# A change to a kernel

A Trainium2 kernel in raw Bass. Each change is traced through the code before it is run; then its result is given, and at the end why.

## The inputs

From the reference program:

~~~python
D_MODEL = 1024
BATCH = 1
SEQ = 256
DEPTH = 1
CTX_LEN = 256
GRID_W = 64
A_HEADS = 4
A_DK = 128
A_DV = 128
A_KW = A_HEADS * A_DK
A_VW = A_HEADS * A_DV
A_CHUNK = 64
B_GROUPS = 4
B_GW = 128
B_W = B_GROUPS * B_GW
B_CHUNK = 2 * GRID_W
D_FF = -(-8 * D_MODEL // (3 * 256)) * 256
N_MOD = 6
EPS = 1e-6
CTX_STATE_COLS = 2 * A_KW + A_VW
SPLIT_IDX = (A_KW, 2 * A_KW, 2 * A_KW + A_VW, 3 * A_KW + A_VW, 3 * A_KW + 2 * A_VW,
             3 * A_KW + 2 * A_VW + B_W, 3 * A_KW + 2 * A_VW + 2 * B_W,
             3 * A_KW + 2 * A_VW + 2 * B_W + D_MODEL)
IN_COLS = 3 * A_KW + 2 * A_VW + 2 * B_W + 2 * D_MODEL
DEPTH_2 = 2
GLA_HEADS = 4
GLA_DK = 128
GLA_DV = 256
GLA_GATE_RANK = 16
GLA_GATE_TAU = 16.0
GLA_CHUNK = 64
GLA_PROJ = GLA_HEADS * (2 * GLA_DK + 2 * GLA_DV) + GLA_GATE_RANK
SWA_HEADS = 16
SWA_KV_HEADS = 4
SWA_GROUP = SWA_HEADS // SWA_KV_HEADS
SWA_HEAD_DIM = 64
SWA_WINDOW = 128
SWA_BLOCK = 128
ROT_DIM = SWA_HEAD_DIM // 4
ROPE_THETA = 500000.0
def setup_inputs(seed=0):
    out = dict(first_inputs(seed))
    for name, value in second_inputs(seed + 1).items():
        if name != "x":
            out[name + "_2"] = value
    return out
def setup_inputs(seed=0):
    import zlib
    import numpy as np
    out = dict(_drawn_inputs(seed))
    spreads = {}
    factors = {'ctx': 6.684,
     'c_ctx': 8.0,
     'b_mod': 3.808,
     'g_norm_a': 3.344,
     'ln_v_g': 5.54,
     'ln_v_b': 8.0,
     'b_s': 3.652,
     'norm_g_2': 3.778,
     'gla_b_g2_2': 4.394,
     'gla_norm_g_2': 7.933,
     'kv_mod_b_2': 6.692,
     'kv_norm_g_2': 8.0,
     'swa_sinks_2': 64.0,
     'final_norm_g_2': 8.841}
    for name, (base, spread) in spreads.items():
        noise = np.random.default_rng([zlib.crc32(name.encode()), seed]).standard_normal(out[name].shape)
        drawn = base * np.exp(spread * noise) if base else spread * noise
        out[name] = __import__('jax').numpy.asarray(drawn.astype(out[name].dtype))
    for name, factor in factors.items():
        out[name] = (out[name] * factor).astype(out[name].dtype)
    return out
~~~

## The kernel

This version passes the check below. Parts that the changes do not touch are left out, as marked.

~~~python
from contextlib import ExitStack
import numpy as np
from concourse import bass, mybir
D, T, P, KT = 1024, 256, 128, 8
FF = 2816
FT = FF // P
HEADS, CHUNK, NCH = 4, 64, 4
RING = 4
SLOT = 2048
EXPERTS, PH, TOPK = 16384, 8, 16
EPS = 1e-6
PAIRS = EXPERTS // (2 * P)
# ... lines 13 to 30 left out
        self.sems = sems
# ... lines 32 to 68 left out
def build(nc, a, out):
    f32, u32, i32 = mybir.dt.float32, mybir.dt.uint32, mybir.dt.int32
    ALU, ACT, AX = mybir.AluOpType, mybir.ActivationFunctionType, mybir.AxisListType
    MUL, ADD, SUB = ALU.mult, ALU.add, ALU.subtract
    ctx = ExitStack()
    with ctx:
# ... lines 75 to 107 left out
        def slot(n):
            return ring[:, n % RING, :]
# ... lines 110 to 123 left out
        NAMES = (["consts_in", "x_in", "ctx_in", "mix_in", "sub_in", "wgl_in", "pos_in", "wg2_in", "cact", "act_step", "dve_step",
# ... lines 125 to 131 left out
                  "mod_row", "mod_cols", "att_sfree", "hs", "vvar", "vstd", "modulated", "wexp", "cums", "zln", "up_hi", "up_lo", "h_lo", "hf_hi", "hf_lo", "wd_hi", "wd_lo", "down", "x_new", "xstd", "mod_in0", "mod_in1"]
                 + [f"loaded{i}" for i in range(RING)])
        sems = {n: ctx.enter_context(nc.semaphore(n)) for n in NAMES}
# ... lines 135 to 143 left out
        M2 = cut([("hf", FT * T), ("sil", 1024)])
        after_m2 = FT * T + 1024
        hf_split = nc.alloc_sbuf_tensor_at("hf_split", [P, 2, FT, T], f32r, offset=arena_at + 4 * after_m2)
        wd_split = nc.alloc_sbuf_tensor_at("wd_split", [P, 2, 2, SLOT], f32r, offset=arena_at + 4 * (after_m2 + 2 * FT * T))
# ... lines 148 to 185 left out
        SECTIONS = ([(a["w_mod"], 8, "mod_acc", 1)]
# ... lines 187 to 194 left out
                    + [(a["w_up"], 2, "up_lo", 1), (a["mod_w0"], 1, "mod_acc", 1)] * (FT // 2)
                    + [(a["w_down"], 2, "rows", 1), (a["mod_w0"], 1, "mod_acc", 1)] * DOWN_MODS
                    + [(a["w_down"], FT // 2 - 2 * DOWN_MODS, "rows", 1)]
# ... lines 198 to 204 left out
        UP, DOWN, n = [], [], 0
        for dram, panels, signal, _ in SECTIONS:
            if dram is a["w_up"]:
                UP += range(n, n + panels)
# ... lines 209 to 218 left out
        for _, panels, signal, per in SECTIONS:
            projs += panels * (2 if signal in ("up_lo", "q_lo") else per * (signal == "proj")) + 2 * PAIRS * (signal is None)
# ... lines 221 to 250 left out
        def _(sync):
# ... lines 252 to 257 left out
            total = {"proj": 0, "mod_acc": 0, "rows": 0, "up_lo": 0, "q_lo": 0}
            at = {}
            def load(src):
# ... lines 261 to 263 left out
                sync.dma_start(slot(n), src).then_inc(sems[f"loaded{n % RING}"], 16)
# ... lines 265 to 269 left out
            for dram, panels, signal, per in SECTIONS:
                if signal is not None:
                    k0 = at.get(id(dram), 0)
                    at[id(dram)] = k0 + panels
                    for k in range(panels):
                        total[signal] += per
                        if signal in ("up_lo", "q_lo"):
# ... lines 277 to 324 left out
        def _(pe):
# ... lines 326 to 328 left out
            def next_panel():
# ... lines 330 to 332 left out
                return slot(n)
# ... lines 334 to 396 left out
                        last.then_inc(sems["proj"], 1)
# ... lines 398 to 404 left out
                        last.then_inc(sems["proj"], 1)
# ... lines 406 to 414 left out
            def lin_scores(m, h, dirs):
                for d in range(dirs):
                    qi, ki = kt(m[f"qi{d}"], 4), kt(m[f"ki{d}"], 4)
                    for c in range(NCH):
                        tt, hf = c // 2, c % 2
                        s = slice(c * CHUNK, (c + 1) * CHUNK)
# ... lines 421 to 424 left out
            def lin_states(m, h, dirs, E, vcols, behind):
                for d in range(dirs):
# ... lines 427 to 429 left out
                    for r in range(3):
                        c = r if d == 0 else NCH - 1 - r
                        tt, hf = c // 2, c % 2
                        rows = slice(CHUNK * hf, CHUNK * hf + CHUNK)
# ... lines 434 to 483 left out
            def peer(l):
# ... lines 485 to 492 left out
                def keys(h, back):
                    pe.wait_ge(*e.tile_out(back + 1))
                    pe.wait_ge(*e.tile_out(back))
                    for tt in range(2):
                        bank = rank_bank(2 * h + tt)
                        for half in range(2):
                            last = mm(bank[:, half * P:(half + 1) * P], qT[:, 2 * h + half, tt * P:(tt + 1) * P],
                                      subT[:, half, :], start=True, stop=True)
# ... lines 501 to 517 left out
                    last.then_inc(sems["proj"], 1)
# ... lines 519 to 539 left out
                            last.then_inc(sems["proj"], 1)
# ... lines 541 to 629 left out
            def x_tiles(n):
                for _ in range(n):
# ... lines 632 to 636 left out
                    for k in range(KT):
                        half = slice(m % 2 * P, m % 2 * P + P)
                        if m // 2 in (6, 7):
                            last = mm(bank[:, 0:2 * P], Hx[:, k, half], w[:, k, :], start=(k == 0), stop=(k == KT - 1))
                        else:
                            last = mm(bank[:, 0:T], w[:, k, half], Hx[:, k, :], start=(k == 0), stop=(k == KT - 1))
                    last.then_inc(sems["proj"], 1)
# ... lines 644 to 714 left out
            def up(p):
                w = wd_split[:, p % 2, :, :].rearrange("p s (k c) -> p s k c", k=KT)
# ... lines 717 to 726 left out
                        last.then_inc(sems["proj"], 1)
                pe.wait_ge(sems["up_hi"], 2 * p + 2)
                if p == 0:
                    pe.wait_ge(sems["up_lo"], 1)
# ... lines 731 to 735 left out
                else:
                    for j in range(2):
                        part(j, 0, 0, True, False)
                        part(j, 0, 1, False, False)
                        if j == 0:
                            pe.wait_ge(sems["up_lo"], p + 1)
# ... lines 742 to 744 left out
            for n in range(FT // 2):
# ... lines 746 to 748 left out
            def down(n, j, d, a_, b_):
                w = wd_split[:, n % 2, a_, :].rearrange("p (j d) -> p j d", j=2)
                return mm(BK[d // 2][:, d % 2 * T:(d % 2 + 1) * T], w[:, j, d * P:(d + 1) * P], hf_split[:, b_, 2 * n + j, :],
                          start=(n == j == a_ == b_ == 0 and d % 2 == 0), stop=(n == FT // 2 - 1 and j == 1 and a_ == 1),
                          skip_group_check=True)
            for n in range(FT // 2 - 1):
# ... lines 755 to 767 left out
            pe.wait_ge(sems["hf_lo"], FT // 2)
            pe.wait_ge(sems["wd_hi"], FT)
            pe.wait_ge(sems["wd_lo"], FT)
            for d in range(KT):
                for j in range(2):
                    for a_, b_ in ((0, 0), (0, 1), (1, 0)):
                        last = down(FT // 2 - 1, j, d, a_, b_)
# ... lines 775 to 811 left out
                    last.then_inc(sems["proj"], 1)
# ... lines 813 to 848 left out
                last.then_inc(sems["proj"], 1)
# ... lines 850 to 863 left out
                last.then_inc(sems["proj"], 1)
# ... lines 865 to 876 left out
            def att_scores(h):
                g, r = h // 4, slice(64 * (h % 2), 64 * (h % 2) + 64)
# ... lines 879 to 919 left out
        def _(act):
# ... lines 921 to 964 left out
            def peer(l, scale_col, shift):
                def hi_q(h):
                    m = QUERY[l][h]
                    act.wait_ge(sems[f"loaded{m % RING}"], 16 * (m // RING + 1 + (PAIRS * l if m % RING < 2 else 0)))
                    for j in range(2):
                        half = slice(j * D, (j + 1) * D)
                        A(q_split[:, h % 2, 0, half], slot(m)[:, half], ACT.Copy).then_inc(sems["q_hi"], 1)
# ... lines 972 to 1037 left out
                        act.wait_ge(sems["proj"], done + b - 1)
# ... lines 1039 to 1068 left out
                for b in range(2, 4):
                    act.wait_ge(sems["rows" if b % 2 else "w_free0"], (FT // 2 if b % 2 else 0) + PAIRS * l + 1)
                    hi_v(b, b)
                act.wait_ge(sems["mixed"], MIXED * (l + 1))
                with act.Fori(0, PAIRS // 2 - 1) as i:
                    e.loop(i, {"loaded0": 16, "loaded1": 16})
                    for b in range(4, 8):
                        act.wait_ge(sems["rows" if b % 2 else "w_free0"],
                                    i * 2 + ((FT // 2 if b % 2 else 0) + PAIRS * l + b // 2))
# ... lines 1078 to 1176 left out
            e.tiles("proj", 16)
            def hi_up(p):
                m = UP[p]
                act.wait_ge(sems[f"loaded{m % RING}"], 16 * (m // RING + 1))
                for j in range(2):
                    half = slice(j * D, (j + 1) * D)
                    A(wd_split[:, p % 2, 0, half], slot(m)[:, half], ACT.Copy).then_inc(sems["up_hi"], 1)
# ... lines 1184 to 1192 left out
            hf = kt(M2["hf"], FT)
            def hf_hi(n):
                A(hf_split[:, 0, 2 * n:2 * n + 2, :], hf[:, 2 * n:2 * n + 2, :], ACT.Copy).then_inc(sems["hf_hi"], 1)
            def hi_down(n):
                m = DOWN[n]
                act.wait_ge(sems[f"loaded{m % RING}"], 16 * (m // RING + 1))
                for j in range(2):
                    half = slice(j * D, (j + 1) * D)
                    A(wd_split[:, n % 2, 0, half], slot(m)[:, half], ACT.Copy).then_inc(sems["wd_hi"], 1)
            for n in range(FT // 2):
                for j in range(2):
                    evac("proj", sil[:, n % 2, j, :], ACT.Silu)
                if n + 1 < FT // 2:
# ... lines 1206 to 1211 left out
                e.tiles("proj", 2)
                act.wait_ge(sems["proj"], e.seen["proj"])
                if n + 1 < FT // 2:
# ... lines 1215 to 1218 left out
            hf_hi(FT // 2 - 2)
            act.wait_ge(*e.tile_out(1))
            hf_hi(FT // 2 - 1)
            for n in range(2, FT // 2):
                act.wait_ge(sems["rows"], n - 1)
                hi_down(n)
            e.skip("rows", FT // 2)
# ... lines 1226 to 1230 left out
            A(nrm[:, 1, :], nrm[:, 1, :], ACT.Sqrt, scale=1.0 / D).then_inc(sems["std"], 1)
# ... lines 1232 to 1340 left out
        def _(dve):
# ... lines 1342 to 1393 left out
            def norm(src, dst, g, shift):
                dve.wait_ge(sems["ms"], e.more("ms"))
                TS(nrm[:, 0, :], BK[7][:, 0:T], 1.0 / D, EPS, MUL, ADD).then_inc(sems["var"], 1)
# ... lines 1397 to 1405 left out
            def residual(name, gate, mods_behind=(), also={}):
                for k in range(KT):
                    bank, free = ring_tile(name)
                    STT(xT[:, k, :], bank[:, 0:T], modc[:, gate + k:gate + k + 1], xT[:, k, :], MUL, ADD).then_inc(free, 1)
                    if k in mods_behind:
                        used(1)
                        mod_between(1, 16)
                    if k in also:
                        also[k]()
                dve.wait_ge(*e.tile_out())
            lins = [0, 0]
            def lin(m, dirs, E, root_buf, dv, s0, last_steps):
                sc = m["sc"].rearrange("p (b q n) -> p b q n", b=2, q=4)
                oT = kt(m["oT"], 4 * E)
                for h in range(HEADS):
# ... lines 1421 to 1423 left out
                    for d in range(dirs):
                        for hf in range(2):
                            rows, cols = slice(64 * hf, 64 * hf + 64), slice(64 * hf, 64 * hf + 64)
# ... lines 1427 to 1479 left out
            def peer(l):
                make_gain(0, 32, V("norm_g_2")[:, (2 * l + 1) * 8:(2 * l + 2) * 8])
                norm(xT, hP, gain[:, 0, :], True)
                for k in range(KT):
                    dve.wait_ge(sems["h"], H_PEER[l] * KT + k + 1)
                    STT(h_split[:, 1, k, :], hP[:, k, :], modc[:, 24 + k:25 + k], h_split[:, 0, k, :].bitcast(f32), ADD, SUB
# ... lines 1486 to 1513 left out
                def pick(h, tt):
# ... lines 1515 to 1517 left out
                    rows = [(bank[:, half * P:(half + 1) * P], s2[:, half * P:(half + 1) * P],
                             topv[:, tt, h, half, :], topi[:, tt, h, half, :]) for half in range(2)]
# ... lines 1520 to 1522 left out
                def rank(tt, name, k):
# ... lines 1524 to 1540 left out
                    elif name == "place":
# ... lines 1542 to 1544 left out
                        TT(cv, cv, M5["sm"][:, 0:8].unsqueeze(2).broadcast_to([P, 8, 16]), SUB).then_inc(sems["peer_sm"], 1)
# ... lines 1546 to 1552 left out
                    elif name == "where":
                        half, part = k // 3, k % 3
                        e4 = M5["eq"].rearrange("p (h k a) -> p h k a", h=8, k=16)
                        if part == 0:
                            ins = TT(eq, M5["cbf" if half else "caf"].unsqueeze(2).broadcast_to([P, P, 16]), iota16, ALU.is_equal)
                        elif part == 1:
                            ins = TT(e4, e4, topif[:, :, half, :].unsqueeze(2).broadcast_to([P, 8, 16, 16]), MUL)
                        else:
                            ins = dve.tensor_reduce(sel[:, tt, half, :], eq, AX.X, ADD)
# ... lines 1562 to 1571 left out
                def lo(r, j, view):
                    dve.wait_ge(sems["hi"], e.more("hi"))
                    TT(t_split[:, 1 - j, 1, :].rearrange("p (k c) -> p k c", k=KT), ring[:, r, :].rearrange(view, k=KT, j=2)[:, j],
                       t_split[:, 1 - j, 0, :].rearrange("p (k c) -> p k c", k=KT).bitcast(f32), SUB).then_inc(sems["split"], 1)
# ... lines 1576 to 1595 left out
                def value_lo(b, at):
                    dve.wait_ge(sems["w_hi"], e.more("w_hi"))
                    TT(w_split[:, b % 2, 1, :], arena[:, bass.ds(at * T, T)], w_split[:, b % 2, 0, :].bitcast(f32), SUB
# ... lines 1599 to 1607 left out
                e.tiles("proj", 16)
# ... lines 1609 to 1614 left out
                        e.tiles("proj", 1)
# ... lines 1616 to 1671 left out
                residual("turn", 40)
            dve.wait_ge(sems["consts_in"], e.more("consts_in", 32))
            g = V("lb_gamma").rearrange("p (l n) -> p l n", l=2)
            TT(lbs[:, 0, :], g[:, 0, :], g[:, 1, :], SUB).then_inc(sems["lb"], 1)
# ... lines 1676 to 1679 left out
            for root in (macc[:, 0, :], nrm[:, 0, :]):
                dve.wait_ge(sems["ms"], e.more("ms"))
                TS(root, BK[7][:, 0:T], 1.0 / D, EPS, MUL, ADD).then_inc(sems["var"], 1)
# ... lines 1683 to 1714 left out
            def exponents(d):
# ... lines 1716 to 1721 left out
                TT(chunks(M1["tB"]), last, x4, SUB).then_inc(sems["expo"], 1)
# ... lines 1723 to 1725 left out
            e.tiles("proj", 4)
# ... lines 1727 to 1734 left out
            e.tiles("proj", 4)
# ... lines 1736 to 1756 left out
            def ctx_states(d):
                dve.wait_ge(sems["s0"], e.more("s0"))
                dve.tensor_copy(S0[:, d, :, :], BK[3 + 4 * (1 - d)][:, :].rearrange("p (h n) -> p h n", h=4)).then_inc(sems["s0_in"], 1)
            e.tiles("proj", 8)
            for _ in range(4):
                e.tiles("turn", 1)
                e.tiles("proj", 1)
            dve.wait_ge(*e.tile_out())
            for d in range(2):
                TT(M1[f"qi{d}"], M1[f"qi{d}"], M1["q"], MUL)
                ins = TT(M1[f"qd{d}"], M1[f"qd{d}"], M1["q"], MUL)
            ins.then_inc(sems["lin_in"], 1)
            ctx_states(0)
            used(1)
            mod_between(1, 0)
            used(1)
            mod_between(1, 0)
            mod_out(16, 32, V("b_mod")[:, 16:48])
            dve.memset(M1["sc"], 0.0).then_inc(sems["dve_step"], 1)
            dve.wait_ge(sems["dve_step"], e.stepped())
            ctx_states(1)
            for _ in range(4):
                e.tiles("turn", 1)
                e.tiles("proj", 1)
            e.tiles("proj", 4 + 4)
            e.tiles("turn", 6)
            v_out = e.tile_out()
            e.tiles("proj", 4 + 8)
            e.tiles("turn", 2)
            lin(M1, 2, 1, M1["tB"], P, lambda d, h: S0[:, d, h, :], normed)
            dve.wait_ge(*v_out)
            vS1 = M1["vS"].rearrange("p (t n) -> p t n", t=2)
            stat = M1["stat"]
            for tt in range(2):
                dve.bn_stats(stat[:, 0:6], vS1[:, tt, :]).then_inc(sems["dve_step"], 1)
                dve.wait_ge(sems["dve_step"], e.stepped())
                dve.bn_aggr(stat[:, 6 + 2 * tt:8 + 2 * tt], stat[:, 0:6]).then_inc(sems["dve_step"], 1)
                dve.wait_ge(sems["dve_step"], e.stepped())
            TS(stat[:, 12:14], stat[:, 7:10:2], EPS, None, ADD).then_inc(sems["vvar"], 1)
            dve.wait_ge(sems["vstd"], e.more("vstd"))
            dve.reciprocal(stat[:, 14:16], stat[:, 12:14]).then_inc(sems["dve_step"], 1)
            dve.wait_ge(sems["dve_step"], e.stepped())
            for tt in range(2):
                TS(vS1[:, tt, :], vS1[:, tt, :], stat[:, 6 + 2 * tt:7 + 2 * tt], stat[:, 14 + tt:15 + tt], SUB, MUL).then_inc(sems["dve_step"], 1)
                dve.wait_ge(sems["dve_step"], e.stepped())
                TT(vS1[:, tt, :], vS1[:, tt, :], M1["ln_v_g"], MUL).then_inc(sems["dve_step"], 1)
                dve.wait_ge(sems["dve_step"], e.stepped())
                ins = TT(vS1[:, tt, :], vS1[:, tt, :], M1["ln_v_b"], ADD)
            ins.then_inc(sems["vln"], 1)
            u4 = kt(M1["u"], 4)
            for g in range(4):
                bank, free = ring_tile("turn")
                bs = M1["b_s"][:, g * P:(g + 1) * P].unsqueeze(1).broadcast_to([P, 2, P])
                TT(macc[:, 2, :].rearrange("p (t n) -> p t n", t=2), bank[:, 0:T].rearrange("p (t n) -> p t n", t=2), bs, ADD
                   ).then_inc(free, 1)
                dve.wait_ge(*e.tile_out())
                ins = TT(u4[:, g, :], u4[:, g, :], macc[:, 2, :], MUL)
                if g < 3:
                    ins.then_inc(sems["dve_step"], 1)
                    dve.wait_ge(sems["dve_step"], e.stepped())
            ins.then_inc(sems["sgu"], 1)
            e.tiles("proj", 4)
            used(10)
            for _ in range(2):
                used(1)
                mod_between(1, 16)
            mg, sgb = kt(M1["fg0"], 8), Hc
            for k in range(KT):
                bank, free = ring_tile("proj")
                TT(mg[:, k, :], bank[:, 0:T], ctxT[:, k, :], MUL).then_inc(free, 1)
                if k % 4 == 3:
                    used(1)
                    mod_between(1, 16)
            for k in range(KT):
                bank, free = ring_tile("proj")
                TT(sgb[:, k, :], bank[:, 0:T], sgb[:, k, :], MUL).then_inc(free, 1)
                dve.wait_ge(*e.tile_out())
                ins = TT(mg[:, k, :], mg[:, k, :], sgb[:, k, :], ADD)
                if k == KT - 1:
                    ins.then_inc(sems["merged"], 1)
# ... lines 1837 to 1849 stand in the diff
            for k in range(KT):
                dve.wait_ge(sems["h"], 2 * KT + k + 1)
                STT(h_split[:, 1, k, :], hT2[:, k, :], modc[:, 24 + k:25 + k], h_split[:, 0, k, :].bitcast(f32), ADD, SUB
                    ).then_inc(sems["h_lo"], 1)
            hf = kt(M2["hf"], FT)
            sil = M2["sil"].rearrange("p (b j t) -> p b j t", b=2, j=2)
            def hf_lo(n):
                dve.wait_ge(sems["hf_hi"], n + 1)
                part = slice(2 * n, 2 * n + 2)
                TT(hf_split[:, 1, part, :], hf[:, part, :], hf_split[:, 0, part, :].bitcast(f32), SUB).then_inc(sems["hf_lo"], 1)
            def lo_down(n):
                for j in range(2):
                    half = slice(j * D, (j + 1) * D)
                    dve.wait_ge(sems["wd_hi"], 2 * n + j + 1)
                    TT(wd_split[:, n % 2, 1, half], slot(DOWN[n])[:, half], wd_split[:, n % 2, 0, half].bitcast(f32), SUB
                       ).then_inc(sems["wd_lo"], 1)
            for n in range(FT // 2):
# ... lines 1867 to 1875 stand in the diff
                    bank, free = ring_tile("proj")
# ... lines 1877 to 1885 stand in the diff
            for n in range(2, FT // 2):
                if n % 2 == 0:
                    used(2)
                    mod_between(1, 16)
                lo_down(n)
            used(FT // 2 - 2 * DOWN_MODS)
            for k in range(KT):
                if k % 2 == 0:
                    dve.wait_ge(*((sems["down"], k // 2 + 1) if k < 6 else (sems["rows"], FT // 2)))
                STT(xT[:, k, :], BK[k // 2][:, k % 2 * T:(k % 2 + 1) * T], modc[:, 40 + k:41 + k], xT[:, k, :], MUL, ADD
                    ).then_inc(sems["x_new"], 1)
            dve.wait_ge(sems["x_new"], KT)
            mod_out(0, 48, V("mod_b_2")[:, 0:48])
            STT(gain[:, 0, :], modc[:, 8:16], 1.0, V("norm_g_2")[:, 0:8], ADD, MUL).then_inc(sems["modulated"], 1)
            dve.wait_ge(sems["modulated"], 1)
            TT(gain[:, 0, :], gain[:, 0, :], V("g_final"), MUL).then_inc(sems["dve_step"], 1)
            dve.wait_ge(sems["dve_step"], e.stepped())
            dve.wait_ge(sems["ms"], e.more("ms"))
            TS(nrm[:, 0, :], BK[7][:, 0:T], 1.0 / D, EPS, MUL, ADD).then_inc(sems["dve_step"], 1)
            dve.wait_ge(sems["dve_step"], e.stepped())
            STT(nrm[:, 1, :], nrm[:, 0, :], float(EPS * D), BK[7][:, T:2 * T], MUL, ADD).then_inc(sems["var"], 1)
            dve.wait_ge(sems["std"], e.more("std"))
            dve.reciprocal(macc[:, 2, :], nrm[:, 1, :]).then_inc(sems["dve_step"], 1)
            dve.wait_ge(sems["dve_step"], e.stepped())
            for k in range(KT):
                STT(hT[:, k, :], xT[:, k, :], gain[:, 0, k:k + 1], macc[:, 2, :], MUL, MUL).then_inc(sems["hs"], 1)
            dve.wait_ge(sems["xstd"], 1)
            dve.reciprocal(nrm[:, 0, :], nrm[:, 0, :]).then_inc(sems["dve_step"], 1)
            dve.wait_ge(sems["dve_step"], e.stepped())
            for k in range(KT):
                ins = STT(xT[:, k, :], xT[:, k, :], V("g_final")[:, k:k + 1], nrm[:, 0, :], MUL, MUL)
            ins.then_inc(sems["dve_step"], 1)
            dve.wait_ge(sems["dve_step"], e.stepped())
            e.tiles("turn", 5)
            dve.wait_ge(sems["zln"], e.more("zln"))
            STT(M3["cum0"], M3["zA"], 0.0, M3["zB"], ALU.min, SUB).then_inc(sems["dve_step"], 1)
            dve.wait_ge(sems["dve_step"], e.stepped())
            c4 = kt(M3["cum0"], 4)
            for h in range(4):
                ins = dve.tensor_tensor_scan(c4[:, h, :], C("scan_g"), c4[:, h, :], 0.0, MUL, ADD)
            ins.then_inc(sems["dve_step"], 1)
            dve.wait_ge(sems["dve_step"], e.stepped())
            x4 = chunks(M3["cum0"])
            TT(chunks(M3["tA"]), x4[:, :, :, CHUNK - 1:CHUNK].broadcast_to([P, 4, NCH, CHUNK]), x4, SUB).then_inc(sems["expo"], 1)
            dve.memset(M3["sc"], 0.0).then_inc(sems["dve_step"], 1)
            dve.wait_ge(sems["dve_step"], e.stepped())
            for n in range(4):
                used(1)
                mod_between(1, 16)
            e.tiles("proj", 8)
            dve.wait_ge(*e.tile_out())
            dve.wait_ge(sems["exps"], e.more("exps"))
            TT(M3["qi0"], M3["qi0"], M3["q"], MUL)
            TT(M3["ki0"], M3["ki0"], M3["k"], MUL)
            TT(M3["kd0"], M3["kd0"], M3["k"], MUL).then_inc(sems["lin_in"], 1)
            for n in range(4):
                used(1)
                mod_between(1, 16)
            mod_out(0, 16, V("kv_mod_b"), dst=kvm)
            used(4)
            e.tiles("proj", 8)
            og_out = []
            for turns, tiles in ((1, 1), (1, 1), (1, 1), (1, 1), (0, 4)):
                e.tiles("turn", turns)
                for _ in range(tiles):
                    e.tiles("proj", 1)
                    og_out.append(e.tile_out())
            lin(M3, 1, 2, M3["zA"], 2 * P, lambda d, h: None, gated)
            residual("proj", 16)
            used(4)
            peer(0)
            mod_out(0, 48, V("mod_b_2")[:, 48:96])
            STT(gain[:, 1, :], modc[:, 8:16], 1.0, V("norm_g_2")[:, 16:24], ADD, MUL)
            STT(gain[:, 0, :], kvm[:, 8:16], 1.0, V("kv_norm_g"), ADD, MUL).then_inc(sems["modulated"], 1)
            dve.wait_ge(sems["modulated"], 2)
            norm(xT, hT, gain[:, 0, :], True)
            used(3)
            dve.wait_ge(sems["pos_in"], e.more("pos_in", 32))
            ang, nn, tmp = M4["ang"][:, 0:T], M4["ang"][:, T:2 * T], M4["ang"][:, 2 * T:3 * T]
            dve.tensor_copy(tmp, M4["pos"].bitcast(i32)).then_inc(sems["dve_step"], 1)
# ... lines 1966 to 1968 left out
            magic = 12582912.0
            TS(nn, ang, float(1 / (2 * np.pi)), magic, MUL, ADD).then_inc(sems["dve_step"], 1)
            dve.wait_ge(sems["dve_step"], e.stepped())
            TS(nn, nn, magic, None, SUB).then_inc(sems["dve_step"], 1)
            dve.wait_ge(sems["dve_step"], e.stepped())
            c1, c2 = 6.28125, float(np.float32(np.round((2 * np.pi - 6.28125) * 2 ** 20) / 2 ** 20))
            for c in (c1, c2, float(2 * np.pi - c1 - c2)):
                STT(ang, nn, -c, ang, MUL, ADD).then_inc(sems["dve_step"], 1)
                dve.wait_ge(sems["dve_step"], e.stepped())
            TS(ang, ang, float(np.float32(3.1415925)), float(np.float32(-3.1415925)), ALU.min, ALU.max).then_inc(sems["dve_step"], 1)
            dve.wait_ge(sems["dve_step"], e.stepped())
            TS(tmp, ang, -1.0, None, MUL).then_inc(sems["dve_step"], 1)
            dve.wait_ge(sems["dve_step"], e.stepped())
            TT(nn, ang, tmp, ALU.max).then_inc(sems["trig"], 1)
            for k in range(KT):
                STT(hT2[:, k, :], xT[:, k, :], gain[:, 1, k:k + 1], nrm[:, 0, :], MUL, MUL).then_inc(sems["hs"], 1)
            kS, qS, tR = kt(M4["kS"], 4), kt(M4["qS"], 8), M4["tR"].rearrange("p (b t) -> p b t", b=2)
            def rope(n):
                dst = kS[:, n, :] if n < 4 else qS[:, n - 4, :]
                bank, free = ring_tile("turn")
                TT(tR[:, 0, :], bank[:, 0:T], M4["sinT"], MUL).then_inc(free, 1)
                TT(dst, dst, M4["cosT"], MUL).then_inc(sems["dve_step"], 1)
                dve.wait_ge(sems["dve_step"], e.stepped())
                dve.wait_ge(*e.tile_out())
                TT(dst, dst, tR[:, 0, :], ADD).then_inc(sems["roped"], 1)
                dve.wait_ge(sems["roped"], n + 1)
            dve.wait_ge(sems["rope_in"], e.more("rope_in"))
            e.tiles("proj", 1)
            for n in range(3):
                e.tiles("proj", 1)
                rope(n)
            e.tiles("proj", 1)
            rope(3)
            e.tiles("proj", 1)
            dve.wait_ge(*e.tile_out())
            vP = M4["vP"].rearrange("p (n s c) -> p n s c", n=8, s=2)
            dve.memset(M4["vP"], 0.0).then_inc(sems["dve_step"], 1)
            dve.wait_ge(sems["dve_step"], e.stepped())
            for s in range(2):
                ins = dve.tensor_copy(vP[:, :, s, 64 * s:64 * s + 64], M4["vS"].rearrange("p (n c) -> p n c", n=8))
            ins.then_inc(sems["vpad"], 1)
            e.tiles("proj", 1)
            for n in range(4, 11):
                e.tiles("proj", 1)
                rope(n)
            rope(11)
            sS = M4["sS"].rearrange("p (b n) -> p b n", b=2)
            pS = M4["pS"].rearrange("p (b n) -> p b n", b=2)
            am = M4["am"].rearrange("p (b n) -> p b n", b=2)
            def att_max(h):
                b, sink = h % 2, V("sinks")[:, h:h + 1]
                dve.wait_ge(sems["att_s"], e.more("att_s"))
                STT(sS[:, b, :], BK[b][:, 0:3 * P], 0.125, M4["band"], MUL, ADD).then_inc(sems["att_sfree"], 1)
                dve.wait_ge(sems["att_sfree"], h + 1)
                dve.tensor_reduce(am[:, b, 0:1], sS[:, b, 0:P], AX.X, ALU.max)
                dve.tensor_reduce(am[:, b, 1:2], sS[:, b, P:3 * P], AX.X, ALU.max).then_inc(sems["dve_step"], 1)
                dve.wait_ge(sems["dve_step"], e.stepped())
                TS(am[:, b, 2:4], am[:, b, 0:2], sink, -1.0, ALU.max, MUL).then_inc(sems["dve_step"], 1)
                dve.wait_ge(sems["dve_step"], e.stepped())
                TS(am[:, b, 4:6], am[:, b, 2:4], sink, None, ADD).then_inc(sems["att_max"], 1)
            def att_div(h):
                b = h % 2
                dve.wait_ge(sems["att_exp"], e.more("att_exp"))
                TT(am[:, b, 8:10], am[:, b, 6:8], am[:, b, 4:6], ADD).then_inc(sems["dve_step"], 1)
                dve.wait_ge(sems["dve_step"], e.stepped())
                dve.reciprocal(am[:, b, 10:12], am[:, b, 8:10]).then_inc(sems["dve_step"], 1)
                dve.wait_ge(sems["dve_step"], e.stepped())
                TS(pS[:, b, 0:P], pS[:, b, 0:P], am[:, b, 10:11], None, MUL)
                TS(pS[:, b, P:3 * P], pS[:, b, P:3 * P], am[:, b, 11:12], None, MUL).then_inc(sems["att_p"], 1)
            att_max(0)
            for h in range(16):
                if h + 1 < 16:
                    att_max(h + 1)
                att_div(h)
            e.tiles("turn", 16)
            residual("proj", 16)
            used(8)
            peer(1)
            norm(xT, xT, V("final_norm_g"), False)
        @block.gpsimd
        def _(pool):
            e = Counts(sems)
            pool.dma_start(subT, a["subT"][0]).then_inc(sems["sub_in"], 16)
            pool.wait_ge(sems["modulated"], 1)
            pool.dma_start(wgl, a["gla_gl"]).then_inc(sems["wgl_in"], 16)
            pool.dma_start(M3["wg2"][0:16, :], a["gla_wg2"]).then_inc(sems["wg2_in"], 16)
            def lo_q(l, h):
                for j in range(2):
                    half = slice(j * D, (j + 1) * D)
                    pool.wait_ge(sems["q_hi"], 2 * (PH * l + h) + j + 1)
# ... lines 2059 to 2064 stand in the diff
            pool.dma_start(subT, a["subT"][1]).then_inc(sems["sub_in"], 16)
            pool.wait_ge(sems["modulated"], 2)
            pool.dma_start(M4["pos"].bitcast(i32), a["pos"]).then_inc(sems["pos_in"], 16)
            pool.dma_start(M4["band"], a["band"]).then_inc(sems["pos_in"], 16)
            for h in range(PH):
                lo_q(1, h)
def kernel(**inputs):
    import concourse.bacc as _bacc
    from concourse.bass_utils import run_bass_kernel_spmd as _run
    def x(name):
        return np.asarray(inputs[name])
    def col_panels(w, cols=256):
        k, n = w.shape
        return np.ascontiguousarray(w.reshape(k // P, P, n // cols, cols).transpose(2, 1, 0, 3)).reshape(n // cols, P, SLOT)
    def columns(v):
        return np.asarray(v).reshape(-1, P).T
    vecs = {"c": x("c"), "c_ctx": x("c_ctx"), "c_2": x("c_2"), "b_mod": x("b_mod"), "g_mix": x("g_mix"), "g_ffn": x("g_ffn"),
            "g_final": x("g_final"), "lb_gamma": x("lb_gamma"), "g_norm_a": x("g_norm_a"), "mod_b_2": x("mod_b_2"),
            "norm_g_2": x("norm_g_2"), "gla_b_g2": x("gla_b_g2_2"), "gla_norm_g": x("gla_norm_g_2"),
            "kv_mod_b": x("kv_mod_b_2"), "kv_norm_g": x("kv_norm_g_2"), "final_norm_g": x("final_norm_g_2")}
    parts = []
    for name, size in VEC_SIZES:
        if name in vecs:
            parts.append(columns(vecs[name]))
        else:
            parts.append(np.broadcast_to(x("swa_sinks_2").reshape(1, 16), (P, 16)))
    iota = np.arange(P)
    scan = np.ones((2, P, 2 * T), np.float32)
    scan[0, :, 0] = 0
    scan[0, :, T::CHUNK] = 0
    scan[1, :, T - 1] = 0
    scan[1, :, T + CHUNK - 1::CHUNK] = 0
    rot = np.zeros((P, P), np.float32)
    inv = np.zeros((P, 1), np.float32)
    freq = (np.float32(500000.0) ** (-np.arange(0, 16, 2, dtype=np.float32) / np.float32(16))).astype(np.float32)
    for b in (0, 64):
        for i in range(8):
            rot[b + i + 8, b + i] = -1.0
            rot[b + i, b + i + 8] = 1.0
            inv[b + i] = inv[b + i + 8] = freq[i]
    q, k = iota[:, None], iota[None, :]
    no = np.float32(-1e30)
    own = np.where(k <= q, np.float32(0), no)
    prev = np.where(k > q, np.float32(0), no)
    cons = {"ident": np.eye(P), "ones": np.ones((P, P)), "iota": np.broadcast_to(iota, (P, P)), "rot": rot,
            "scan_g": scan[0][:, T:], "inv_freq": inv,
            "half_pi": np.full((P, 1), np.pi / 2)}
    s, t = np.arange(P)[:, None] % CHUNK, np.arange(CHUNK)[None, :]
    masks = np.stack([np.stack([s <= t] * 2, 1), np.stack([s >= t] * 2, 1)], 1).astype(np.int32)
    gla = x("gla_w_in_2")[0]
    kv = x("kv_w_2")
    kdup = np.concatenate([kv[:, g * 64:(g + 1) * 64] for g in range(4) for _ in range(2)], 1)
    w_up = x("w_up")[0].reshape(D, 2, FF // 256, 256).transpose(0, 2, 1, 3).reshape(D, 2 * FF)
    arrays = {
        "vec": np.concatenate(parts, 1).astype(np.float32),
        "con": np.concatenate([np.asarray(cons[n], np.float32) for n, _ in CONST_SIZES], 1),
        "masks": masks, "band": np.concatenate([own, prev, own], 1),
        "mix": np.concatenate([scan[0], scan[1]] + [np.broadcast_to(x(n).reshape(1, 512), (P, 512)) for n in ("ln_v_g", "ln_v_b", "b_s")], 1),
        "xT": x("x")[0].T.reshape(KT, P, T).transpose(1, 0, 2),
        "ctxT": x("ctx")[0].T.reshape(KT, P, T).transpose(1, 0, 2),
        "wsT": x("w_s")[0].transpose(2, 0, 1),
        "w_mod": col_panels(x("w_mod")[0]), "w_in": col_panels(x("w_in")[0]),
        "w_pab": np.concatenate([col_panels(x("w_pa")[0], 512), col_panels(x("w_pb")[0], 512)]),
        "w_o": col_panels(x("w_o")[0]), "w_up": col_panels(w_up),
        "w_down": x("w_down")[0].reshape(FT // 2, 2, P, D).transpose(0, 2, 1, 3).reshape(FT // 2, P, SLOT),
        "mod_w0": col_panels(x("mod_w_2")[0]), "mod_w1": col_panels(x("mod_w_2")[1]),
        "gla_qk": col_panels(gla[:, 0:1024]), "gla_v": col_panels(gla[:, 1024:2048]), "gla_og": col_panels(gla[:, 2048:3072]),
        "gla_gl": gla[:, 3072:].reshape(KT, P, 16).transpose(1, 0, 2), "gla_wg2": x("gla_w_g2_2")[0],
        "gla_out": col_panels(x("gla_w_out_2")[0]),
        "peer_wq": np.stack([col_panels(x("peer_w_q_2")[l]) for l in range(2)]),
        "subT": x("peer_subkeys_2").transpose(0, 3, 1, 2),
        "peer_u": np.stack([col_panels(x("peer_u_2")[l].T) for l in range(2)]),
        "peer_v": x("peer_v_2").reshape(2, 64, 2, P, D).transpose(0, 1, 3, 2, 4).reshape(2, 64, P, SLOT),
        "kv_mod": col_panels(x("kv_mod_w_2")), "kv_k": col_panels(kdup), "kv_v": col_panels(kv[:, 256:512]),
        "swa_q": col_panels(x("swa_w_q_2")[0]), "swa_out": col_panels(x("swa_w_out_2")[0]),
        "pos": np.broadcast_to(x("positions_2").reshape(1, T), (P, T)),
    }
    nc = _bacc.Bacc("TRN2", target_bir_lowering=False, num_devices=1)
    feed, aps = {}, {}
    for name, v in arrays.items():
# ... lines 2145 to 2147 left out
    out = nc.dram_tensor("out_0", (1, T, D), mybir.dt.float32, kind="ExternalOutput").ap()
# ... lines 2149 to 2151 left out
~~~

## The check

Each version is built for the chip and then run in the instruction-level simulator with its race detector on. The run must end, and the outputs must be finite and agree with the reference within bounds. A version can fail by a data race, a semaphore race, a deadlock, NaN or inf, wrong values, a read of memory that it has not written, or a refusal by the build. The simulator fills memory that was never written with NaN and refuses most reads of bytes that still belong to an earlier tile.

## Change 1, to the kernel above

~~~diff
--- before.py
+++ after.py
@@ -1837,13 +1837,7 @@
                 if k % 4 == 3:
                     used(1)
                     mod_between(1, 16)
-            def lo_up(p):
-                for j in range(2):
-                    half = slice(j * D, (j + 1) * D)
-                    dve.wait_ge(sems["up_hi"], 2 * p + j + 1)
-                    ins = TT(wd_split[:, p % 2, 1, half], slot(UP[p])[:, half], wd_split[:, p % 2, 0, half].bitcast(f32), SUB)
-                ins.then_inc(sems["up_lo"], 1)
-            residual("proj", 16, (1, 3), {5: lambda: lo_up(0), 6: lambda: lo_up(1)})
+            residual("proj", 16, (1, 3))
             used(2)
             make_gain(0, 32, V("g_ffn"))
             norm(xT, hT2, gain[:, 0, :], True)
@@ -1867,9 +1861,7 @@
                 e.tiles("proj", 2)
                 used(2)
                 mod_between(1, 16)
-                if n + 1 < FT // 2:
-                    lo_up(2 * n + 2)
-                else:
+                if n + 1 == FT // 2:
                     lo_down(0)
                 dve.wait_ge(*e.tile_out())
                 for j in range(2):
@@ -1877,9 +1869,7 @@
                     TT(hf[:, 2 * n + j, :], bank[:, 0:T], sil[:, n % 2, j, :], MUL).then_inc(free, 1)
                 if n >= 2:
                     hf_lo(n - 2)
-                if n + 1 < FT // 2:
-                    lo_up(2 * n + 3)
-                else:
+                if n + 1 == FT // 2:
                     lo_down(1)
             for n in (FT // 2 - 2, FT // 2 - 1):
                 hf_lo(n)
@@ -2059,6 +2049,13 @@
                     ins = pool.tensor_tensor(q_split[:, h % 2, 1, half], slot(QUERY[l][h])[:, half],
                                              q_split[:, h % 2, 0, half].bitcast(f32), SUB)
                 ins.then_inc(sems["q_lo"], 1)
+            for p in range(FT):
+                for j in range(2):
+                    half = slice(j * D, (j + 1) * D)
+                    pool.wait_ge(sems["up_hi"], 2 * p + j + 1)
+                    ins = pool.tensor_tensor(wd_split[:, p % 2, 1, half], slot(UP[p])[:, half],
+                                             wd_split[:, p % 2, 0, half].bitcast(f32), SUB)
+                ins.then_inc(sems["up_lo"], 1)
             for h in range(PH):
                 lo_q(0, h)
             pool.wait_ge(sems["ranked"], 2 * PH)
~~~

### Trace

1. The diff, hunk by hunk.
   - Hunk 1: DVE loses `lo_up`, and `residual("proj", 16, (1, 3), {...})` becomes `residual("proj", 16, (1, 3))`. It touches `wd_split[:, b, 1, :]`, ring slots `slot(UP[p])`, and semaphores `up_hi` and `up_lo`.
   - Hunk 2: in the `FT // 2` loop the first `lo_up(2 * n + 2)` goes and `lo_down(0)` stays for the last n.
   - Hunk 3: the second `lo_up(2 * n + 3)` goes and `lo_down(1)` stays for the last n.
   - Hunk 4: in the gpsimd block, after `def lo_q` and before `for h in range(PH): lo_q(0, h)`, a loop of `FT` = 22 panels does the same subtraction and increments `up_lo` once per panel.

2. Coverage of the removed work. The old calls were p = 0 and 1 in the residual, then for n = 0..9 p = 2n+2 and 2n+3, ending at 20 and 21. That is 22 panels. The new loop runs p = 0..21, so `up_lo` would still end at 22 with one increment per panel. The count agrees.

3. The new instruction by itself. Output is `wd_split[:, p % 2, 1, half]` in SBUF; the inputs are a ring slot in SBUF and `wd_split[:, p % 2, 0, half].bitcast(f32)` in SBUF. No operand is in PSUM, which the Trainium skill (PSUM, rule 3) forbids to GpSimd. The form matches `lo_q`, an f32 tensor minus an f32 view into a split tensor, with [P, 1024] on each side (`half` is `slice(j * D, (j + 1) * D)`, D = 1024). Partitions are the same on all three, so each Q7 core reads only partitions it serves. Legality closes on these operands.

4. The wait inside it. For p = 0, j = 0 it needs `up_hi` >= 1, for p = 0, j = 1 it needs 2, for p = 10, j = 1 it needs 22, and for p = 21, j = 1 it needs 44. ACT gives `up_hi` one increment per half: `A(wd_split[:, p % 2, 0, half], ...).then_inc(sems["up_hi"], 1)`, 44 in all. These thresholds are attainable in value.

5. Placement on the Pool queue. Does Pool reach the loop in time? Its stream in program order is:
   - `pool.dma_start(subT, a["subT"][0])`
   - `pool.wait_ge(sems["modulated"], 1)`
   - `pool.dma_start(wgl, ...)` and `pool.dma_start(M3["wg2"][0:16, :], ...)`
   - the new loop, p = 0..21
   - `lo_q(0, h)`.

   The `def lo_q` emits nothing, so the wait on `modulated` precedes the first new subtraction. The Pool block uses one instruction stream, so nothing after an unmet wait is issued.

6. Who increments `modulated` first? The printed DVE stream has `STT(gain[:, 0, :], modc[:, 8:16], 1.0, V("norm_g_2")[:, 0:8], ADD, MUL).then_inc(sems["modulated"], 1)`, followed by `dve.wait_ge(sems["modulated"], 1)`. The second increment is after `peer(0)`, followed by `dve.wait_ge(sems["modulated"], 2)`. Those two waits fit a count in which the first increment is the one after the FFN. Could an earlier increment stand in the left-out lines? That would make `dve.wait_ge(sems["modulated"], 1)` no wait for the write in front of it. The Pool wait also guards the DMA into `M3["wg2"]`, which belongs to the next section. The printed uses give the value 1 only after the down projection.

7. What stands in front of that increment on DVE? Backwards: `dve.wait_ge(sems["x_new"], KT)`; the STTs reading `BK[k // 2]` behind `sems["down"]` and `(sems["rows"], FT // 2)`; `lo_down`; and for each n = 0..10 the pair `bank, free = ring_tile("proj")` with `hf` written from PE's up tiles. `hf_lo(n)` further needs `hf_hi`, which ACT makes from `hf`. So `modulated` = 1 needs all 22 up panels to be finished by PE.

8. What does PE need for the up panels? In `up(p)`: `pe.wait_ge(sems["up_hi"], 2 * p + 2)`, then `if p == 0: pe.wait_ge(sems["up_lo"], 1)`. For p = 0, ACT can bring `up_hi` to 2. The `up_lo` wait needs one increment, and the only printed producer is now the Pool loop. Other panels wait with `pe.wait_ge(sems["up_lo"], p + 1)`, for instance 11 at p = 10 and 22 at p = 21.

9. Closing the circle with values. `up_lo` = 0, `modulated` = 0. PE sits at `up_lo` >= 1 in `up(0)`. Pool sits at `modulated` >= 1, in front of p = 0. DVE does its n = 0 trip as far as the tiles that PE makes: `ring_tile("proj")` needs `proj` increments that PE gives in `up`, after its wait. The loop cannot move to n = 1, and the increment of `modulated` is after n = 10, the down loop and `x_new`. Each waits for the next, on every schedule.

10. Can DVE slip past without PE's tile? The hi and lo parts of one panel accumulate into the same bank, and `last.then_inc(sems["proj"], 1)` in `up` is issued by PE in program order. For p >= 1 the two printed parts, `part(j, 0, 0, ...)` and `part(j, 0, 1, ...)`, precede the `up_lo` wait at j = 0, but p = 0 comes first and stops. The lines in front of the `proj` increment in `up` are left out (717 to 726). Even if a `proj` increment were issued ahead of the p = 0 wait, DVE would still need the tiles of p = 1..21, and PE cannot leave `up(0)`. The cycle stands.

11. Sync and ACT also stop. Sync frees slots of `w_up` panels by `total["up_lo"]`, so with `up_lo` at 0 the ring of 4 cannot reload them; no slot is overwritten early.

12. Could a race be met before the stall? The new Pool writes into `wd_split[:, :, 1, :]` are never issued, so they cannot collide with earlier tenants of that arena or with ACT. In hunk 1 the removed DVE waits on `up_hi` stood in front of the residual tiles k = 6, 7 and the norm. The residual STTs keep their own `ring_tile("proj")` waits, and the norm keeps `dve.wait_ge(sems["ms"], ...)`, so those reads stay ordered with PE. The `h_split` writes keep `dve.wait_ge(sems["h"], 2 * KT + k + 1)`. `lo_down(0)` and `lo_down(1)` at n = 10 would now follow Pool's writes in `wd_split` instead of DVE's, but are not reached. How ACT's `hi_up` orders against `up_lo` is in left-out lines; it can add a wait, not an `up_lo` increment that the printed count of 22 leaves room for.

13. Weighing. The arithmetic, counts and operands of the moved subtraction are fine. Its position behind `pool.wait_ge(sems["modulated"], 1)` makes Pool wait for an event that lies beyond the up projection, and the up projection waits for Pool at `up_lo` >= 1. This holds on every schedule and comes before any new access executes. The forecast is a hang at `up(0)`.

Verdict before the run: it deadlocks (chance of passing: 2 in 100).

### Result

The version deadlocked.

~~~text
DeadlockException: Deadlock detected!
simulate(): machine quiescent with 9 timeline(s) still parked — deadlock:
  Core 0: DVE waits for ACT, ACT waits for PE, PE waits for PL, PL waits for DVE.
  The program has branches, so an instruction said to be still to come may never run.
  Core 0: DVE is stuck at I-18337 (EventSemaphore, just before kernel.py:1869): bank5 (Sem117) is 46 and must be >= 47. ACT I-14462 (Activation, kernel.py:930) would add 1, but comes 1 instruction after I-14460, where ACT is stuck; 220 more instructions would add to it.
  Core 0: ACT is stuck at I-14460 (Activation, kernel.py:930): proj (Sem114) is 72 and must be >= 73. PE I-1802 (Matmult, kernel.py:724) would add 1, but comes 40 instructions after I-1746, where PE is stuck; 385 more instructions would add to it.
  Core 0: PE is stuck at I-1746 (EventSemaphore, just before kernel.py:724): up_lo (Sem196) is 0 and must be >= 1. PL I-22631 (TensorTensor, kernel.py:2056) would add 1, but comes 4 instructions after I-22626, where PL is stuck; 21 more instructions would add to it.
  Core 0: PL is stuck at I-22626 (DMACopy, kernel.py:2043): modulated (Sem191) is 0 and must be >= 1. DVE I-18728 (TensorScalarPtr, kernel.py:1889) would add 1, but comes 211 instructions after I-18337, where DVE is stuck; 1 more instruction would add to it.
  Core 0: SP is stuck
~~~

## Trying a fix

The message shows this cycle: PL is stuck at modulated 0, must be >= 1, while PE needs up_lo >= 1, ACT proj 73 and DVE bank5 47. The repair is to let Pool issue its subtractions for all 22 panels before waiting on modulated.

~~~diff
--- before.py
+++ after.py
@@ -2040,7 +2040,4 @@
             e = Counts(sems)
             pool.dma_start(subT, a["subT"][0]).then_inc(sems["sub_in"], 16)
-            pool.wait_ge(sems["modulated"], 1)
-            pool.dma_start(wgl, a["gla_gl"]).then_inc(sems["wgl_in"], 16)
-            pool.dma_start(M3["wg2"][0:16, :], a["gla_wg2"]).then_inc(sems["wg2_in"], 16)
             def lo_q(l, h):
                 for j in range(2):
@@ -2057,4 +2054,7 @@
                                              wd_split[:, p % 2, 0, half].bitcast(f32), SUB)
                 ins.then_inc(sems["up_lo"], 1)
+            pool.wait_ge(sems["modulated"], 1)
+            pool.dma_start(wgl, a["gla_gl"]).then_inc(sems["wgl_in"], 16)
+            pool.dma_start(M3["wg2"][0:16, :], a["gla_wg2"]).then_inc(sems["wg2_in"], 16)
             for h in range(PH):
                 lo_q(0, h)
~~~

Pool reaches the subtractions after one DMA issue, up_hi releases each half, and up_lo climbs to 22 without modulated. The three moved lines still precede lo_q and keep their counts. The new risk is the first writes into wd_split, which no longer stand behind DVE's own waits: they rely on the wait on ACT's up_hi to cover the arena's earlier users. That ordering is likely, through the loads and the PE tiles, so a pass is expected. Chance of passing: 84 in 100.

The patched version passed the check.

The pass confirms that Pool can finish its loop once it stands ahead of the wait on `modulated`; the patched version was not run on a chip. The patch cures the fault, adds no semaphore wait and keeps the subtraction on Pool. The two DMAs that moved with the wait give up nothing: `modulated` comes after all 22 panels anyway. The forecast's ordering of the first `wd_split` writes rests on left-out lines, marked likely; the race detector found nothing against it.

## Why change 1 failed

The rule is in the code and confirmed by the run: a producer must not stand, on its own queue, behind a wait whose release needs its consumer to have got past its wait for that producer. Before the change DVE issued `lo_up` itself, ahead of its own increment of `modulated`, so Pool's wait held back nothing that PE needed before that increment.

A chip would hang too (not run): the waits are real semaphore waits, and the Trainium skill (Debugging Trainium Hangs) names an unsatisfiable set of waits as a usual cause.

The trace in hindsight. The forecast was right, by the right cause. Steps 5 to 9 decided it. Step 9 is incomplete: it closes the circle through PE, Pool and DVE with DVE at `ring_tile("proj")`, while the message has DVE at `bank5`, held by ACT, which is held by `proj`. Step 6 inferred from two waits that no earlier increment of `modulated` is left out; the value 0 settles that for the stall. Step 10's doubt about `proj` increments ahead of the wait did not matter, as its own argument said. Steps 11 and 12 lean on left-out lines for Sync and `hi_up`; the patched version, in which the Pool writes do execute, met no race.

To carry over. When work that signals a semaphore moves to another engine's queue, list every wait already ahead of the new place and check that none of them is released only after the consumer has passed its wait for that signal, directly or through other engines.
